# A change to a kernel

A Trainium2 kernel in Tile. Each change is traced through the code before it is run; then its result is given, and at the end why.

## The inputs

From the reference program:

~~~python
D_MODEL = 1024
BATCH = 1
SEQ = 1024
DEPTH = 1
HEAD_DIM = 64
RWKV_HEADS = 8
RWKV_WIDTH = RWKV_HEADS * HEAD_DIM
ATT_HEADS = 8
ATT_WIDTH = ATT_HEADS * HEAD_DIM
IDX_HEADS = 8
IDX_DIM = 64
DECAY_RANK = 64
AAA_RANK = 64
GATE_RANK = 128
MAX_TOPK = 256
Q_BLOCK = 128
ROPE_THETA = 10000.0
D_FF = ((8 * D_MODEL // 3 + 255) // 256) * 256
NORM_EPS = 1e-6
LNX_EPS = 64e-5
RWKV_COLS = 3 * RWKV_WIDTH + DECAY_RANK + AAA_RANK + GATE_RANK
ATT_COLS = 3 * ATT_WIDTH
IDX_COLS = IDX_HEADS * IDX_DIM + IDX_DIM + IDX_HEADS
GATE_COLS = 2 * D_MODEL
IN_COLS = RWKV_COLS + ATT_COLS + IDX_COLS + GATE_COLS
kernel_name = "hybrid_rwkv7_dsa_gated_block"
_drawn_inputs = setup_inputs
def setup_inputs(seed: int = 0) -> dict:
    key = jax.random.key(seed)
    ks = jax.random.split(key, 24)
    nrm = lambda k, shape, s: jax.random.normal(k, shape, jnp.float32) * s
    return {
        "x": jax.random.normal(ks[0], (BATCH, SEQ, D_MODEL), jnp.float32),
        "norm1_g": 1.0 + nrm(ks[1], (D_MODEL,), 0.05),
        "w_in": nrm(ks[2], (D_MODEL, IN_COLS), D_MODEL ** -0.5),
        "tshift_mu": jax.random.uniform(ks[3], (RWKV_COLS,), jnp.float32),
        "w_decay_up": nrm(ks[4], (DECAY_RANK, RWKV_WIDTH), 0.5 * DECAY_RANK ** -0.5),
        "w0": nrm(ks[5], (RWKV_WIDTH,), 0.5),
        "a_up": nrm(ks[6], (AAA_RANK, RWKV_WIDTH), 0.5 * AAA_RANK ** -0.5),
        "a0": nrm(ks[7], (RWKV_WIDTH,), 0.5),
        "g_up": nrm(ks[8], (GATE_RANK, RWKV_WIDTH), GATE_RANK ** -0.5),
        "k_k": 0.85 + nrm(ks[9], (RWKV_WIDTH,), 0.05),
        "k_a": 1.0 + nrm(ks[10], (RWKV_WIDTH,), 0.05),
        "r_k": nrm(ks[11], (RWKV_HEADS, HEAD_DIM), 0.1),
        "lnx_g": 1.0 + nrm(ks[12], (RWKV_WIDTH,), 0.05),
        "lnx_b": nrm(ks[13], (RWKV_WIDTH,), 0.01),
        "w_o_rwkv": nrm(ks[14], (RWKV_WIDTH, D_MODEL), RWKV_WIDTH ** -0.5),
        "w_o_att": nrm(ks[15], (ATT_WIDTH, D_MODEL), ATT_WIDTH ** -0.5),
        "w_out": nrm(ks[16], (D_MODEL, D_MODEL), D_MODEL ** -0.5),
        "norm2_g": 1.0 + nrm(ks[17], (D_MODEL,), 0.05),
        "w_ffn_in": nrm(ks[18], (D_MODEL, 2 * D_FF), D_MODEL ** -0.5),
        "w_ffn_out": nrm(ks[19], (D_FF, D_MODEL), D_FF ** -0.5),
        "normf_g": 1.0 + nrm(ks[20], (D_MODEL,), 0.05),
    }
def setup_inputs(seed=0):
    import zlib
    import numpy as np
    out = dict(_drawn_inputs(seed))
    spreads = {}
    factors = {'w_decay_up': 2.862, 'k_k': 50.771, 'k_a': 2.728, 'lnx_g': 3.531, 'lnx_b': 25.071}
    for name, (base, spread) in spreads.items():
        noise = np.random.default_rng([zlib.crc32(name.encode()), seed]).standard_normal(out[name].shape)
        drawn = base * np.exp(spread * noise) if base else spread * noise
        out[name] = __import__('jax').numpy.asarray(drawn.astype(out[name].dtype))
    for name, factor in factors.items():
        out[name] = (out[name] * factor).astype(out[name].dtype)
    return out
~~~

## The kernel

This version passes the check below. Parts that the changes do not touch are left out, as marked.

~~~python
import math
from collections import deque
from contextlib import ExitStack, nullcontext
import numpy as np
import concourse.bass as bass
import concourse.tile as tile
from concourse import mybir
from concourse._compat import with_exitstack
F32 = mybir.dt.float32
F32R = mybir.dt.float32r
BF16 = mybir.dt.bfloat16
I32 = mybir.dt.int32
I16 = mybir.dt.int16
U16 = mybir.dt.uint16
I8 = mybir.dt.int8
AF = mybir.ActivationFunctionType
ALU = mybir.AluOpType
AX = mybir.AxisListType
D = 1024
# ... lines 20 to 26 stand in the diff
BIG = 1.0e30
CT_R, CT_K, CT_V, CT_WA, CT_GD = 0, 4, 8, 12, 13
CT_Q, CT_AK, CT_AV = 14, 18, 22
CT_IQ, CT_IK = 26, 30
CT_GA, CT_GB = 31, 39
NCT = 47
P_N1, P_N2, P_NF, P_MU, P_W0, P_A0, P_KK, P_KA, P_LG, P_LB, P_RK = 0, 8, 16, 24, 38, 42, 46, 50, 54, 58, 62
# ... lines 34 to 36 left out
def block_kernel(ctx: ExitStack, tc: tile.TileContext, ins: dict, outT: bass.AP, stop=None, dbg=None):
    nc = tc.nc
    V, A, G, T, SY = nc.vector, nc.scalar, nc.gpsimd, nc.tensor, nc.sync
    cp = ctx.enter_context(tc.tile_pool(name="cp", bufs=1))
    wp = ctx.enter_context(tc.tile_pool(name="wp", bufs=2))
    tp = ctx.enter_context(tc.tile_pool(name="tp", bufs=4))
    dp = ctx.enter_context(tc.tile_pool(name="dp", bufs=1, space=bass.MemoryType.DRAM))
    psA = ctx.enter_context(tc.tile_pool(name="psA", bufs=3, space=bass.MemoryType.PSUM))
    psM = ctx.enter_context(tc.tile_pool(name="psM", bufs=5, space=bass.MemoryType.PSUM))
    par = cp.tile([128, NPAR], F32, name="par")
# ... lines 47 to 53 stand in the diff
    V.tensor_scalar(omu, par[:, P_MU:P_MU + 14], -1.0, 1.0, op0=ALU.mult, op1=ALU.add)
    hb = cp.tile([128, 16], F32, name="hb")
    V.tensor_scalar(hb[:, 0:8], par[:, P_W0:P_W0 + 8], 0.5, None, op0=ALU.mult)
    V.tensor_scalar(hb[:, 8:12], par[:, P_KA:P_KA + 4], 0.5, None, op0=ALU.mult)
    V.tensor_scalar(hb[:, 12:16], par[:, P_KA:P_KA + 4], -0.5, 1.0, op0=ALU.mult, op1=ALU.add)
    mhalf = cp.tile([128, 16], F32, name="mhalf")
    V.memset(mhalf, -0.5)
# ... lines 61 to 67 stand in the diff
            for ct, n in ((CT_R, 4), (CT_K, 4), (CT_V, 4), (CT_WA, 1), (CT_GD, 1))}
    d_q = scratch("d_q", [2, 8, 64, HT])
    d_k = scratch("d_k", [4, 4, 64, HT])
    d_v = scratch("d_v", [4, 128, HT])
    d_iq = scratch("d_iq", [2, 8, 64, HT])
    d_ik = scratch("d_ik", [2, 64, HT])
    d_g = scratch("d_g", [16, 128, HT])
    d_h = scratch("d_h", [8, 128, HT])
# ... lines 76 to 81 left out
    def acc():
        return psA.tile([128, HT], F32, tag="acc", name="acc")
    def mix():
        return psM.tile([128, HT], F32, tag="mix", name="mix")
    def tmp():
        return tp.tile([128, HT], F32, tag="tmp", name="tmp")
    def split(hi, lo, x):
        A.activation(hi, x, AF.Copy)
        V.tensor_tensor(lo, x, hi.bitcast(F32), op=ALU.subtract)
# ... lines 91 to 93 left out
    def raw_weights(src, nk=8):
        st = wp.tile([128, nk, 128], F32, tag="wst", name="wst", bufs=3)
        wq[0].dma_start(st, src)
        return st
    def weights(src, nk=8, rush=True, st=None, pool=None):
        with tc.high_priority() if rush else nullcontext():
            if st is None:
                st = raw_weights(src, nk)
            hi, lo = ((pool or wp).tile([128, nk, 128], F32R, tag=tag, name=tag, bufs=8 if pool else None)
                      for tag in ("whi", "wlo"))
            split(hi, lo, st)
        return hi, lo
    def mm3(ps, w, act, nk=8, wk=0, ak=0, tok=None):
        whi, wlo = w
        ahi, alo = act
        tok = slice(0, HT) if tok is None else tok
        for k in range(nk):
            T.matmul(ps, whi[:, wk + k, :], ahi[:, ak + k, tok], start=k == 0, stop=False)
            T.matmul(ps, whi[:, wk + k, :], alo[:, ak + k, tok], start=False, stop=False)
            if k % 2:
                yield 4
        for k in range(nk):
# ... lines 116 to 125 stand in the diff
                                 stop=k == nk - 1 and a is alo)
                    yield len(ks)
    fill = deque()
    credit = [0]
    def pump(n):
        credit[0] += n
        while credit[0] > 0 and fill:
            try:
                credit[0] -= abs(next(fill[0]))
            except StopIteration:
                fill.popleft()
        if not fill:
            credit[0] = 0
    beside = [None]
    def ticks(n, m):
        for i in range(m):
            pump(n * (i + 1) // m - n * i // m)
            next(beside[0], None)
    def run(*gens):
        for g in gens:
            for _ in g:
                pass
    def run_over(gen):
        for n in gen:
            if n < 0:
                pump(-n)
# ... lines 152 to 168 left out
    def act_tiles(pool, tag, tags=None):
        hi, lo = ((tags or (f"{tag}hi", f"{tag}lo"))[i] for i in range(2))
        return (pool.tile([128, 8, HT], F32R, tag=hi, name=f"{tag}hi"),
                pool.tile([128, 8, HT], F32R, tag=lo, name=f"{tag}lo"))
    def opened(side, name, **kw):
        stack = ExitStack()
        return stack, stack.enter_context(tc.tile_pool(name=name, bufs=1, side=side, reuse_waits="tile", **kw))
# ... lines 176 to 178 left out
        def tile(self, shape, dt, tag, name):
            return self.pools[tag].tile(shape, dt, tag=tag, name=name)
    class Rms:
        def __init__(self, h, tok=slice(0, HT)):
            self.h, self.tok, self.n = h, tok, (tok.stop - tok.start) // 128
            self.acc = tp.tile([128, HT], F32, tag="sacc", name="sacc", bufs=2)
            self.parts = [self.acc]
        def add(self, k, last=False):
            n = 128 * self.n
            if k == 0:
                A.activation(self.acc[:, :n], self.h[:, 0, self.tok], AF.Square)
            elif last:
                self.parts.append(tmp())
                A.activation(self.parts[1][:, :n], self.h[:, k, self.tok], AF.Square)
            else:
                sq = tmp()
                A.activation(sq[:, :n], self.h[:, k, self.tok], AF.Square)
                V.tensor_tensor(self.acc[:, :n], self.acc[:, :n], sq[:, :n], op=ALU.add)
        def columns(self, rs2=None):
            n, ps = self.n, self.parts
            sss = [mix() for _ in range(n if len(ps) > 1 else 1)]
            for x in ps:
                for t in range(n):
                    T.matmul(sss[t % len(sss)][:, 2 * t:2 * t + 2], x[:, t * 128:(t + 1) * 128], ones[:, 0:2],
                             start=x is ps[0], stop=x is ps[-1])
            rs = cp.tile([128, 4], F32, tag="rs", name="rs", bufs=1)
            m = len(sss)
            for t, ss in enumerate(sss):
                V.tensor_scalar(rs[:, t:n:m], ss[:, 2 * t:2 * n:2 * m], 1.0 / D, 1e-6, op0=ALU.mult, op1=ALU.add)
            if rs2 is None:
                rs2 = cp.tile([128, 4], F32, tag="rs2", name="rs2", bufs=1)
            G.tensor_tensor(rs2[:, :n], rs[:, :n], mhalf[:, :n], op=ALU.pow)
            self.rs2 = rs2
        def spread(self):
            rb = mix()
            for t in range(self.n):
                T.matmul(rb[:, t * 128:(t + 1) * 128], self.rs2[:, t:t + 1].to_broadcast([128, 128]), ident,
                         start=True, stop=True)
            return rb[:, :128 * self.n]
        def row(self):
            rb = self.spread()
            row = tp.tile([128, HT], F32, tag="sacc", name="row", bufs=2)
            A.activation(row, rb, AF.Copy)
            return row
    def gsplit(hi, lo, x, gcol):
        g = par[:, gcol:gcol + 1]
        A.activation(hi, x, AF.Copy, scale=g)
        V.scalar_tensor_tensor(lo, x, g, hi.bitcast(F32), op0=ALU.mult, op1=ALU.subtract)
# ... lines 227 to 231 left out
    def proj(ct, us, out, off=0):
        w = weights(ins["w_in"][ct])
        for half, u in enumerate(us):
# ... lines 235 to 243 left out
        V.tensor_tensor(y, x, rows[half], op=ALU.mult)
        A.activation(s, y, AF.Copy, scale=omu[:, ct:ct + 1])
# ... lines 246 to 250 left out
    def proj_rwkv(us, pj, groups):
        for g0, n in groups:
            for j in range(n):
                st = stage(pj)
                yield from proj(g0 + j, us, lambda half, ps: shifted(st, half, g0 + j, ps))
                SY.dma_start(d_rw[g0][j], st.rearrange("p h t -> p (h t)"))
    def rope_a(cs, ps, half, off=0, scale=1.0):
# ... lines 258 to 262 left out
    def rope_b(cs, ps, ab, pj, dst, half, off=0, scale=1.0):
        n, t0 = HT - off, half * HT + off
        for i, op in ((1, ALU.subtract), (0, ALU.add)):
# ... lines 266 to 268 left out
            st = stage(pj, F32R)
# ... lines 270 to 273 left out
    def proj_rope(ct, us, pj, cs, dst, scale=1.0, off=0):
        wa, wb = weights(ins["w_in"][ct]), weights(ins["w_in"][ct + 1])
        for half, u in enumerate(us):
# ... lines 277 to 292 left out
    def first(us, xp, pj, cp2, cs):
        hs = [xp[half].tile([128, 8, HT], F32, tag=f"h{half}", name="h") for half in range(2)]
# ... lines 295 to 301 left out
        ws = [tuple(wp.tile([128, 8, 128], F32R, tag=tag, name=tag) for tag in ("whi", "wlo")) for _ in range(2)]
        sqs, raws = [], []
        for half, h in enumerate(hs):
# ... lines 305 to 317 left out
            pss = [acc(), acc()]
# ... lines 319 to 326 left out
            raw = cp2.tile([128, HT], F32, tag=f"raw{half}", name="raw")
            A.activation(raw, pss[0], AF.Copy)
            wa = cp2.tile([128, HT], F32, tag=f"wa{half}", name="wa")
            A.activation(wa, pss[1], AF.Copy)
            raws.append((raw, wa))
        def scale(half):
# ... lines 333 to 336 left out
        def shift():
            st = stage(pj)
# ... lines 339 to 350 left out
    def proj_iq(us, pj, cs, between, sqs, scale, rest, shift, raws):
        off = 256
        sqs[0].columns(rsk[:, 0, :])
        wa = weights(ins["w_in"][CT_IQ], rush=False)
# ... lines 355 to 358 left out
        wb = weights(ins["w_in"][CT_IQ + 1])
        for half, o in enumerate((off, 0)):
# ... lines 361 to 367 left out
        for half in range(2):
# ... lines 369 to 376 left out
    def proj_v(us, pj):
        def flip(raw, half, j):
# ... lines 379 to 381 left out
            st = stage(pj)
            for t in range(4):
                A.activation(st[:, 0, t * 128:(t + 1) * 128], pt[:, t * 128:(t + 1) * 128], AF.Copy,
                             scale=rsk[:, half, t:t + 1])
# ... lines 386 to 388 left out
        for j in range(4):
            def out(half, ps):
                if len(prev) > 1:
                    flip(*prev.pop(0))
                raw = tmp()
                A.activation(raw, ps, AF.Copy)
                prev.append((raw, half, j))
            yield from proj(CT_AV + j, us, out)
# ... lines 397 to 400 left out
    def proj_qk(us, pj, cs):
        for g in range(2):
            yield from proj_rope(CT_AK + 2 * g, us, pj, cs, lambda half: [
                (slice(64 * a, 64 * a + 64), d_k[half][2 * g + a].rearrange("(i e) p t -> i e p t", i=2)) for a in range(2)])
            yield from proj_rope(CT_Q + 2 * g, us, pj, cs, lambda half: [
                (slice(0, 128), d_q[half][:, 4 * g:4 * g + 4])], scale=0.125)
    def proj_gates(half, u, tiles):
        for g in tiles:
            def out(_, ps):
                t = tmp()
                V.tensor_tensor(t, ps, rows[half], op=ALU.mult)
# ... lines 412 to 419 stand in the diff
        wup = p.tile([128, 512], F32, name="wup")
        SY.dma_start(wup, ins["wa_up"])
        gup = p.tile([128, 512], F32, name="gup")
        SY.dma_start(gup, ins["g_up"])
        rmask = p.tile([128, 256], F32, name="rmask")
        SY.dma_start(rmask, ins["rmask"])
        ind16 = p.tile([16, 512], F32R, name="ind16")
        t = tmp()
        SY.dma_start(t[0:16, :], ins["ind16"])
        A.activation(ind16, t[0:16, :], AF.Copy)
        for tag, n in [("wa", 256), ("gd", 256), ("x0", 1024), ("x7", 1024), ("v", 1024), ("x1", 1024), ("x2", 1024),
# ... lines 431 to 436 stand in the diff
        return cmask, wup, gup, rmask, ind, ind16
    def rwkv(half, p, consts, ready=None, ready_y=None):
        cmask, wup, gup, rmask, ind, ind16 = consts
        def t4(tag, shape=(128, 4, 256)):
            return p.tile(list(shape), F32, tag=tag, name=tag)
        for q in range(2 * half, 2 * half + 2):
            c0 = q % 2 * 256
            def load(tag, ct, n):
                t = p.tile([128, n, 256], F32, tag=tag, name=tag)
                (G if q == 0 else SY).dma_start(t, d_rw[ct][:, :, q * 256:(q + 1) * 256].rearrange("c p t -> p c t"))
                return t
            wa = load("wa", CT_WA, 1)[:, 0, :]
            gd = load("gd", CT_GD, 1)[:, 0, :]
            k = load("x0", CT_K, 4)
            r = load("x7", CT_R, 4)
            v = load("v", CT_V, 4)
            pump((64, 36, 24, 34)[q])
            A.activation(wa[0:64, :], wa[0:64, :], AF.Tanh)
            L, ta = t4("x1"), t4("x2")
            for c in range(2):
                pss = [mix(), mix()]
                for e in range(2):
                    ct = 2 * c + e
                    for i, ps in enumerate(pss):
                        half_ = slice(64 * i, 64 * i + 64)
# ... lines 462 to 488 left out
            AR = p.tile([128, 4, 4, 2, 64], F32, tag="AR", name="AR")
            sq = AR.rearrange("p c n s t -> p (c n s t)")[:, 0:1024].rearrange("p (c t) -> p c t", c=4)
# ... lines 491 to 545 left out
            for c in range(2):
                s2 = slice(2 * c, 2 * c + 2)
# ... lines 548 to 558 left out
            bs = p.tile([128, 256], F32, tag="wa", name="bs")
# ... lines 560 to 565 left out
            for c in range(4):
                pr, pa = divmod(c, 2)
                m = p.tile([128, 8, 128], F32, tag=f"x{c}", name="MT")
                pss = [mix(), mix()]
# ... lines 570 to 589 left out
            for pr in range(2):
                n = p.tile([128, 2, 512], F32, tag=f"x{4 + pr}", name="NAT")
                for pa in range(2):
# ... lines 593 to 597 left out
                    with urgent():
                        last = A.activation(n[:, pa, :], ps, AF.Copy)
# ... lines 600 to 638 left out
            both = [(h, pa, 64 - 64 * pa, 64 * pa) for h in range(8) for pa in range(2)]
# ... lines 640 to 667 left out
            def finish(pr, yc, y2):
                pt = mix()
                pg = mix()
# ... lines 671 to 675 left out
                for ct in range(4):
                    A.activation(yT[:, ct, :], pt[:, ct * 128:(ct + 1) * 128], AF.Identity,
                                 scale=par[:, P_LG + ct:P_LG + ct + 1], bias=par[:, P_LB + ct:P_LB + ct + 1])
# ... lines 679 to 682 left out
            for pr in range(2):
                yb = p.tile([128, 2, 512], F32, tag=("P", "x6")[pr], name="yb")
                yc, y2 = yb[:, 0, :], yb[:, 1, :]
                for pa in range(2):
                    c = 2 * pr + pa
                    ba, kb = 64 - 64 * pa, 64 * pa
                    st = sref[0]
                    as_ = [mix(), mix()]
                    for h, ct, ro, hc in hd:
                        T.matmul(as_[h % 2][:, ct * 64:ct * 64 + 64],
                                 AR[ro, ct, c, :, :].rearrange("p s t -> p (s t)"), st[ro, ct, :],
                                 start=True, stop=True)
                    for g in range(2):
# ... lines 696 to 698 left out
                        A.activation(y2.rearrange("p (c g t) -> p c g t", c=4, g=2)[kb:kb + 64, :, g, :],
                                     a4[kb:kb + 64], AF.Copy)
                    pump(6 if half == 0 else 8)
                    ps = mix()
# ... lines 703 to 705 left out
                    A.activation(UV[pr][ba:ba + 64, pa, :], ps[ba:ba + 64, :], AF.Copy, scale=-1.0)
                    if late and pa == 1:
                        finish(*late)
                        late = None
                    else:
                        pump(6 if half == 0 else 8)
                    ps = mix()
# ... lines 713 to 719 stand in the diff
                    if pa == 0:
                        pump(7 if half == 0 else 9)
                py = mix()
                for h, pa, ba, kb in both:
                    hc = hd[h][3]
                    T.matmul(py[kb:kb + 64, hc], MT[2 * pr + pa][:, h, kb:kb + 64], UV[pr][:, pa, hc],
# ... lines 726 to 728 left out
                mn = p.tile([128, 8], F32, tag="mn", name="mn", bufs=2)
                V.tensor_tensor(yc, py, y2, op=ALU.add)
                yh = yc.rearrange("p (h t) -> p h t", h=8)
                V.tensor_reduce(mn, yh, axis=AX.X, op=ALU.add)
                V.tensor_scalar(mn, mn, 1.0 / 64, None, op0=ALU.mult)
                V.tensor_tensor(yh, yh, mn.unsqueeze(2).to_broadcast([128, 8, 64]), op=ALU.subtract)
                A.activation(y2, yc, AF.Square)
                vr = p.tile([128, 8], F32, tag="vr", name="vr", bufs=2)
                V.tensor_reduce(vr, y2.rearrange("p (h t) -> p h t", h=8), axis=AX.X, op=ALU.add)
                V.tensor_scalar(vr, vr, 1.0 / 64, 64e-5, op0=ALU.mult, op1=ALU.add)
                rs = p.tile([128, 8], F32, tag="yrs", name="yrs", bufs=2)
# ... lines 740 to 752 left out
    def masks(bp, p):
        caus = p.tile([128, 128], F32, name="caus")
        bias, kept = {}, {}
        for b in range(8):
            n = (b + 1) * 128
            if b in LATE:
                kept[b] = bp.tile([128, n], F32, name=f"kept{b}")
# ... lines 760 to 764 left out
        bp.tile([128, 16], F32, name="edge")
# ... lines 766 to 802 left out
        V.tensor_scalar(t, si, 31, 0x7fffffff, op0=ALU.arith_shift_right, op1=ALU.bitwise_and)
        V.tensor_tensor(si, si, t, op=ALU.bitwise_xor)
# ... lines 805 to 837 left out
        V.tensor_tensor(top, z, sgn, op=ALU.mult)
# ... lines 839 to 847 left out
        V.tensor_scalar(z, sgn, 32767.5, None, op0=ALU.mult)
# ... lines 849 to 851 left out
        V.tensor_tensor(low, z, sgn, op=ALU.mult)
# ... lines 853 to 867 left out
    def attend(half, p, bias):
        blocks, nk = blocks_of[half], (half + 1) * HT
# ... lines 870 to 890 left out
        def logits(hp, bi, e, kqv, sm):
# ... lines 892 to 896 left out
            last = -NEG
            for ci, (c, w) in enumerate(pieces(n)):
# ... lines 899 to 904 left out
                last = mx[:, ci:ci + 1]
# ... lines 906 to 918 left out
        def values(bi, pts, kqv, py):
            b, v = blocks[bi], kqv[2]
            for j in range(b, -1, -1):
                for e in range(2):
                    T.matmul(py[64 * e:64 * e + 64, bi * 128:(bi + 1) * 128], v[:, j, 64 * e:64 * e + 64],
                             pts[e][j // 4][:, j % 4, :], start=j == b, stop=j == 0)
# ... lines 925 to 928 left out
        def close2(ri, py, hp):
            pb, rb = mix(), None
# ... lines 931 to 954 left out
        def close(closing):
            step, hp, x = closing.pop()
            if step == 2:
                closing.append((3 if half else 4, hp, close2(x, pys[hp], hp)))
            elif step == 3:
                closing.append((4, hp, close3(x, hp)))
            else:
                close4(x, hp)
# ... lines 963 to 1001 left out
    def merge(half, zp, zs):
# ... lines 1003 to 1012 left out
        mt = act_tiles(zp, "m", ("s2", "s3"))
        for d in range(8):
            w = weights(ins["w_o"][d])
            ga, gb = tmp(), tmp()
            SY.dma_start(ga, d_g[half][d])
            SY.dma_start(gb, d_g[half][8 + d])
            pa = acc()
            yield from mm3(pa, w, yt, nk=4)
            V.scalar_tensor_tensor(ga, ga, 1.0, pa, op0=ALU.add, op1=ALU.mult)
            pb = acc()
            yield from mm3(pb, w, yt, nk=4, wk=4, ak=4)
            V.scalar_tensor_tensor(gb, gb, 1.0, pb, op0=ALU.add, op1=ALU.mult)
            V.tensor_tensor(ga, ga, gb, op=ALU.add)
            A.activation(mt[0][:, d, :], ga, AF.Copy, scale=0.5)
            V.scalar_tensor_tensor(mt[1][:, d, :], ga, 0.5, mt[0][:, d, :].bitcast(F32), op0=ALU.mult,
                                   op1=ALU.subtract)
        yield -10
        h = zp.tile([128, 8, HT], F32, tag="s0", name="h")
        load_x(half, h, range(8))
        sq = Rms(h)
        zt = zhi, zlo = act_tiles(zp, "z", ("s1", "s3"))
# ... lines 1034 to 1040 stand in the diff
            else:
                ps = acc()
                yield from mm3(ps, weights(ins["w_out"][d]), mt)
            V.tensor_tensor(h[:, d, :], h[:, d, :], ps, op=ALU.add)
            A.activation(zhi[:, d, :], h[:, d, :], AF.Copy, scale=par[:, P_N2 + d:P_N2 + d + 1])
            SY.dma_start(d_h[half][d], h[:, d, :])
            sq.add(d)
        for d in range(8):
            V.scalar_tensor_tensor(zlo[:, d, :], h[:, d, :], par[:, P_N2 + d:P_N2 + d + 1],
                                   zhi[:, d, :].bitcast(F32), op0=ALU.mult, op1=ALU.subtract)
        zs.extend((zt, sq))
    def mm3_late(pss, ws, act):
        ahi, alo = act
        for ks in (range(7), range(7, 8)):
            for ps, (whi, wlo) in zip(pss, ws):
                for w in (whi, wlo):
                    for k in ks:
                        T.matmul(ps, w[:, k, :], ahi[:, k, :], start=k == 0 and w is whi, stop=False)
                    yield len(ks)
        for ps, (whi, _) in zip(pss, ws):
# ... lines 1061 to 1120 stand in the diff
        yield -22
        rb = sq.spread()
        for k in range(8):
# ... lines 1124 to 1167 stand in the diff
    ctx.enter_context(tc.manual_schedule(engines={mybir.EngineType.PE}))
    su, us = [], []
    for half in (1, 0):
        st, up = opened("left", f"up{half}")
        su.append(st)
        us.insert(0, act_tiles(up, f"u{half}", ("s2", "s3") if half else None))
        if half:
            up1 = up
    sb, bp = opened("right", "bp")
    sc_, cp2 = opened("right", "cs")
    caus, bias, kept = masks(bp, cp2)
    cs = cp2.tile([128, 2, S], F32, name="cs")
    sx = [opened("right", f"xp{half}") for half in range(2)]
    spj, pj = opened("left", "pj")
    run(proj_iq(us, pj, cs, proj_rwkv(us, pj, [(CT_GD, 1)]), *first(us, [p for _, p in sx], pj, cp2, cs)))
    for st, _ in reversed(sx):
        st.close()
    ss, sp = opened("right", "se")
    ss1, sp1 = opened("right", "se1")
# ... lines 1187 to 1191 left out
    with tc.tile_pool(name="se2", bufs=1, side="right", reuse_waits="tile") as sp2:
# ... lines 1193 to 1200 left out
    run(*fill)
    fill.clear()
    fill.append(proj_v(us, pj))
    beside[0] = select(bp, [kept[b] for b in LATE], LATE, 0, bias, None, junkl,
                  lambda n: tmp().bitcast(BF16)[:, :n])
    fill.append(proj_gates(0, us[0], range(16)))
    ss.close()
    sc_.close()
    wq[0] = A
    sr, rp = opened("right", "rw")
    consts = rwkv_consts(rp)
    at0 = []
    def att0():
        spj.close()
        su.pop().close()
        at0.append(opened("right", "at0"))
        gates = proj_gates(1, us[1], range(15))
        for _ in range(16):
            yield next(gates)
# ... lines 1220 to 1226 stand in the diff
        at0[0][0].close()
        sz, zp = opened("left", "zp0")
        zp = Slots({"s0": zp, "s1": zp, "s2": up1, "s3": up1})
        zps.append((sz, zp))
# ... lines 1231 to 1237 stand in the diff
    sr.close()
    with tc.tile_pool(name="at1", bufs=1, side="right", reuse_waits="tile") as ap:
        pump(130)
        for n in attend(1, ap, bias):
            pump(abs(n))
# ... lines 1243 to 1260 stand in the diff
    k = np.zeros((128, 3, 128), np.float32)
    k[:, K_ID] = p == f
    k[:, K_ONE] = 1.0
    k[:, K_CAUS] = np.where(f <= p, 0.0, NEG)
    return k
def _rope():
    inv = (np.float32(1.0) / np.power(np.float32(10000.0), np.arange(32, dtype=np.float32) * np.float32(2.0)
                                      / np.float32(64.0))).astype(np.float32)
    ang = (np.arange(S, dtype=np.float32)[:, None] * inv[None, :]).astype(np.float32).astype(np.float64)
    r = np.zeros((128, 2, S), np.float32)
    r[:, 0] = np.tile(np.cos(ang).T, (4, 1))
    r[:, 1] = np.tile(np.sin(ang).T, (4, 1))
    return r
def _layout(x, norm1_g, w_in, tshift_mu, w_decay_up, w0, a_up, a0, g_up, k_k, k_a, r_k,
            lnx_g, lnx_b, w_o_rwkv, w_o_att, w_out, norm2_g, w_ffn_in, w_ffn_out, normf_g):
    def cols(w):
        k, c = w.shape
        return np.ascontiguousarray(w.reshape(k // 128, 128, c // 128, 128).transpose(2, 1, 0, 3))
# ... lines 1279 to 1283 left out
    def halves(w):
        return w.reshape(D, 2, 4, 2, 32).transpose(0, 1, 3, 2, 4).reshape(D, 512)
    q, k, iq = o_att, o_att + 512, o_idx
    w = np.concatenate([w_in[:, :q], halves(w_in[:, q:q + 512]), halves(w_in[:, k:k + 512]), w_in[:, k + 512:o_idx],
                        halves(w_in[:, iq:iq + 512]), w_in[:, iq + 512:o_gate],
                        np.zeros((D, 56), w_in.dtype), w_in[:, o_gate:]], axis=1)
    a["w_in"] = cols(w)
    a["params"] = np.ascontiguousarray(np.concatenate(
        [vec(v) for v in (norm1_g, norm2_g, normf_g, tshift_mu, w0, a0, k_k, k_a, lnx_g, lnx_b, r_k.reshape(-1))],
        axis=1))
    a["consts"] = _consts()
    a["rope"] = _rope()
    s, t = np.arange(128)[:, None] % 64, np.arange(192)[None, :] % 64
    a["cmask"] = np.where((np.arange(192)[None, :] // 64) == 1, s <= t, s < t).astype(np.float32)
    a["wa_up"] = np.ascontiguousarray(np.concatenate([w_decay_up, a_up], axis=0))
    a["g_up"] = np.ascontiguousarray(g_up)
    a["rmask"] = np.tile((np.arange(256) % 64 != 0).astype(np.float32), (128, 1))
    a["ind"] = (np.arange(128)[:, None] // 64 == np.arange(32)[None, :]).astype(np.float32)
    a["ind16"] = (np.arange(512)[None, :] // 64 == np.arange(16)[:, None] % 8).astype(np.float32)
    a["w_o"] = np.ascontiguousarray(np.concatenate([cols(w_o_rwkv), cols(w_o_att)], axis=2))
    a["w_out"] = cols(w_out)
# ... lines 1305 to 1312 stand in the diff
    from concourse.bass_utils import run_bass_kernel_spmd
    arrays = _layout(**{k: np.asarray(v) for k, v in inputs.items()})
    nc = bacc.Bacc("TRN2", target_bir_lowering=False, num_devices=1)
    ins = {k: nc.dram_tensor(f"in_{k}", v.shape, mybir.dt.from_np(v.dtype), kind="ExternalInput").ap()
           for k, v in arrays.items()}
    out = nc.dram_tensor("out_T", (D, S), F32, kind="ExternalOutput").ap()
    with tile.TileContext(nc) as tc:
        block_kernel(tc, ins, out)
    r = run_bass_kernel_spmd(nc, [{f"in_{k}": v for k, v in arrays.items()}], core_ids=[0])
    got = np.asarray(r.results[0]["out_T"])
    return np.ascontiguousarray(got.T).reshape(1, S, D)
~~~

## The check

Each version is built for the chip and then run in the instruction-level simulator with its race detector on. The run must end, and the outputs must be finite and agree with the reference within bounds. A version can fail by a data race, a semaphore race, a deadlock, NaN or inf, wrong values, a read of memory that it has not written, or a refusal by the build. The simulator fills memory that was never written with NaN and refuses most reads of bytes that still belong to an earlier tile. Tile gives a tile its slot at its first write; tiles of one tag take their slots in the order in which the code first writes them, while other ready work may be reordered; a deadlock over slots is found when the kernel is built. The race detector takes semaphore waits and drains, with what follows from them, as order. Queue order serves between TensorE's matmuls and transposes, except in the row-tile case below; on another engine it does not order a compute instruction's write after an earlier compute instruction's read, whatever the distance. It also counts as data races, when nothing orders them, two engines on one PSUM bank and 32-partition quadrant, reads included; two matmuls from different row tiles of one tiling mode into one bank and quadrant; and two Pool instructions in which different Q7 cores both read or both write the same 16 partitions, the cores being counted from each operand's start partition. A wait on an engine's compute instruction covers its earlier compute instructions. Most reads of SBUF or PSUM bytes last written under another tensor's name are refused, padding included.

## Change 1, to the kernel above

~~~diff
--- before.py
+++ after.py
@@ -20,7 +20,8 @@
 S = 1024
 HT = 512
 NFF = 22
-GROUPS = [(0, 8), (8, 8), (16, 6)]
+EARLY = [(0, 8), (8, 4)]
+JOINT = [(12, 4), (16, 4), (20, 2)]
 TOPK = 256
 C1 = math.exp(-0.5)
 NEG = -3.0e38
@@ -47,7 +48,6 @@
     omu = cp.tile([128, 14], F32, name="omu")
     rsk = cp.tile([128, 2, 4], F32, name="rsk")
     kc = cp.tile([128, 2, 128], F32, name="kc")
-    state = cp.tile([128, 4, 64], F32, tag="S", name="S", bufs=2)
     G.dma_start(kc, ins["consts"][:, 0:2, :])
     ident, ones = kc[:, K_ID, :], kc[:, K_ONE, :]
     A.dma_start(par, ins["params"])
@@ -61,7 +61,7 @@
     widx = cp.tile([128, 8, 8], F32, name="widx")
     halo = cp.tile([128, 14], F32, name="halo")
     smp = ctx.enter_context(tc.tile_pool(name="smp", bufs=1, side="right"))
-    smp.tile([128, 48], F32, name="edge")
+    smp.tile([128, 40], F32, name="edge")
     def scratch(name, shape):
         return [dp.tile(shape, F32, name=f"{name}{h}") for h in range(2)]
     d_rw = {ct: dp.tile([n, 128, S], F32, name=f"d_rw{ct}")
@@ -116,10 +116,9 @@
             T.matmul(ps, wlo[:, wk + k, :], ahi[:, ak + k, tok], start=False, stop=k == nk - 1)
             if k % 4 == 3 or k == nk - 1:
                 yield k % 4 + 1
-    def mm3_last(pss, ws, act, nk, tok=slice(0, HT)):
-        ahi, alo = act
+    def mm3_last(pss, ws, acts, nk, tok=slice(0, HT)):
         for ks in (range(nk - 1), range(nk - 1, nk)):
-            for ps, (whi, wlo) in zip(pss, ws):
+            for ps, (whi, wlo), (ahi, alo) in zip(pss, ws, acts):
                 for w, a in ((whi, ahi), (wlo, ahi), (whi, alo)):
                     for k in ks:
                         T.matmul(ps, w[:, k, :], a[:, k, tok], start=k == 0 and w is whi and a is ahi,
@@ -412,8 +411,7 @@
                 A.activation(t, t, AF.Tanh, scale=0.5)
                 A.dma_start(d_g[half][g], t)
             yield from proj(CT_GA + g, [u], out)
-    V.memset(state, 0.0)
-    sref = [state]
+    sref = [None]
     def rwkv_consts(p):
         ind = p.tile([128, 128], F32, name="ind")[:, 0:32]
         SY.dma_start(ind, ins["ind"])
@@ -431,6 +429,8 @@
                        ("x4", 1024), ("x5", 1024), ("x3", 1024), ("AR", 2048), ("rhs", 512), ("UV0", 1024),
                        ("UV1", 1024), ("BK0", 1024), ("BK1", 1024), ("x6", 1024)]:
             p.tile([128, n], F32, tag=tag, name=tag)
+        sref[0] = p.tile([128, 4, 64], F32, tag="S", name="S", bufs=2)
+        V.memset(sref[0], 0.0)
         cmask = p.tile([128, 192], F32, name="cmask")
         SY.dma_start(cmask, ins["cmask"])
         p.tile([128, 64], F32, name="edge")
@@ -713,7 +713,7 @@
                     for h, ct, ro, hc in hd:
                         T.matmul(ps[ro, ct * 64:ct * 64 + 64], NAT[pr][:, pa, hc], UV[pr][:, pa, hc],
                                  start=True, stop=True)
-                    new = cp.tile([128, 4, 64], F32, tag="S", name="S", bufs=2)
+                    new = p.tile([128, 4, 64], F32, tag="S", name="S", bufs=2)
                     V.tensor_tensor(new, ps[:, 0:256].rearrange("p (c t) -> p c t", c=4), st, op=ALU.add)
                     V.tensor_tensor(new, new, PC[:, :, c:c + 1].to_broadcast([128, 4, 64]), op=ALU.mult)
                     sref[0] = new
@@ -1034,7 +1034,7 @@
         pss = []
         if half == 0:
             pss = [acc(), acc()]
-            yield from mm3_last(pss, [weights(ins["w_out"][d]) for d in range(2)], mt, 8)
+            yield from mm3_last(pss, [weights(ins["w_out"][d]) for d in range(2)], [mt, mt], 8)
         for d in range(8):
             if d < len(pss):
                 ps = pss[d]
@@ -1061,60 +1061,55 @@
             for k in range(8):
                 T.matmul(ps, whi[:, k, :], alo[:, k, :], start=False, stop=k == 7)
             yield 8
-    def ffn_in(f, zs, gi):
+    def ffn_in(half, f, zs, g0, gn):
         z, sq = zs[:2]
-        g0, gn = GROUPS[gi]
         for j in range(gn):
             pg, pu = acc(), acc()
             src = [ins["w_ffn_in"][2 * (g0 + j) + i] for i in range(2)]
-            if gi == j == 0:
+            if g0 + j == 0:
                 ws = [weights(x) for x in src]
                 first_ = mm3_late([pg, pu], ws, z)
                 for i, n in enumerate(first_):
                     yield n
                     if i == 3:
-                        sq.columns()
+                        sq.columns(smp.tile([128, 4], F32, name="rsz") if half == 0 else None)
                 zs.append(sq.row())
                 yield 4
             else:
                 yield from mm3(pg, weights(src[0]), z)
                 yield from mm3(pu, weights(src[1]), z)
-            row = zs[2]
-            x, t = tmp(), tmp()
-            V.tensor_tensor(x, pg, row, op=ALU.mult)
-            A.activation(t, x, AF.Tanh, scale=0.5)
-            V.scalar_tensor_tensor(t, t, 1.0, x, op0=ALU.add, op1=ALU.mult)
-            V.scalar_tensor_tensor(x, pu, 0.5, row, op0=ALU.mult, op1=ALU.mult)
-            V.tensor_tensor(t, t, x, op=ALU.mult)
-            split(f[0][:, j, :], f[1][:, j, :], t)
-    def ffn_out(half, zp, f, gi, sqs=None):
-        gn = GROUPS[gi][1]
-        final = sqs is not None
-        if final:
-            h = zp.tile([128, 8, HT], F32, tag="s1", name="h")
-            sqs.append(Rms(h))
-            for d in range(8):
-                G.dma_start(h[:, d, :], d_h[half][d])
+            x = tmp()
+            swiglu(f, j, pg, pu, zs[2], x, x)
+    def swiglu(f, j, pg, pu, row, x, y):
+        t = tmp()
+        V.tensor_tensor(x, pg, row, op=ALU.mult)
+        A.activation(t, x, AF.Tanh, scale=0.5)
+        V.scalar_tensor_tensor(t, t, 1.0, x, op0=ALU.add, op1=ALU.mult)
+        V.scalar_tensor_tensor(y, pu, 0.5, row, op0=ALU.mult, op1=ALU.mult)
+        V.tensor_tensor(t, t, y, op=ALU.mult)
+        split(f[0][:, j, :], f[1][:, j, :], t)
+    def ffn_out(f, g0, gn, halves):
+        act = {h: tuple(x[:, gn * i:gn * i + gn, :] for x in f) for i, h in enumerate(halves)}
         def w(d):
-            return weights(ins["w_fo1"][d] if final else ins["w_fo0"][gi, d], gn)
-        pss = [acc() for _ in range(1 if final else 2)]
-        yield from mm3_last(pss, [w(d) for d in range(len(pss))], f, gn)
+            return weights(ins["w_fo"][d][:, g0:g0 + gn, :], gn)
+        def add(d, half, ps):
+            t = tmp()
+            SY.dma_start(t, d_h[half][d])
+            V.tensor_tensor(t, t, ps, op=ALU.add)
+            SY.dma_start(d_h[half][d], t)
+        first_ = [(d, half) for d in range(2) for half in halves][:2]
+        ws = {d: w(d) for d in sorted({d for d, _ in first_})}
+        pss = {x: acc() for x in first_}
+        yield from mm3_last(list(pss.values()), [ws[d] for d, _ in first_], [act[h] for _, h in first_], gn)
         for d in range(8):
-            if final:
-                t = h[:, d, :]
-            else:
-                t = tmp()
-                SY.dma_start(t, d_h[half][d])
-            if d < len(pss):
-                ps = pss[d]
-            else:
-                ps = acc()
-                yield from mm3(ps, w(d), f, nk=gn)
-            V.tensor_tensor(t, t, ps, op=ALU.add)
-            if final:
-                sqs[0].add(d)
-            else:
-                SY.dma_start(d_h[half][d], t)
+            for half in halves:
+                ps = pss.get((d, half))
+                if ps is None:
+                    if d not in ws:
+                        ws[d] = w(d)
+                    ps = acc()
+                    yield from mm3(ps, ws[d], act[half], nk=gn)
+                add(d, half, ps)
     def norm_out(half, sq):
         yield -18
         sq.columns()
@@ -1124,44 +1119,136 @@
             u = sq.h[:, k, sq.tok]
             V.scalar_tensor_tensor(u, u, par[:, P_NF + k:P_NF + k + 1], rb, op0=ALU.mult, op1=ALU.mult)
             SY.dma_start(outT[k * 128:(k + 1) * 128, half * HT + sq.tok.start:half * HT + sq.tok.stop], u)
-    def finish_out(half, zp, f):
-        gn = GROUPS[-1][1]
-        h = zp.tile([128, 8, HT], F32, tag="s1", name="h")
-        for d in range(8):
-            G.dma_start(h[:, d, :], d_h[half][d])
-        with tc.tile_pool(name="wf", bufs=8, side="left", reuse_waits="tile") as wf:
-            ws, before = [], None
-            for o in range(0, HT, 256):
-                tok = slice(o, o + 256)
-                sq = Rms(h, tok)
-                if o == 0:
-                    ws = [weights(ins["w_fo1"][d], gn, pool=wf) for d in range(3)]
-                    pss = [acc()[:, :256] for _ in range(3)]
-                    run(mm3_last(pss, ws, f, gn, tok))
-                for d in range(8):
-                    if o == 0 and d < 3:
-                        ps = pss[d]
-                    else:
-                        if o == 0:
-                            ws.append(weights(ins["w_fo1"][d], gn, pool=wf))
-                        ps = acc()[:, :256]
-                        run(mm3(ps, ws[d], f, nk=gn, tok=tok))
-                    V.tensor_tensor(h[:, d, tok], h[:, d, tok], ps, op=ALU.add)
-                    sq.add(d, last=d == 7 and o > 0)
-                    if before is not None and d in (1, 3):
-                        next(before, None)
-                        if d == 3:
-                            run(before)
-                before = norm_out(half, sq)
-                next(before)
-            run(before)
-    def ffn(half, zp, zs, kept):
-        for gi in range(len(GROUPS)):
+    def finish_out(zps, f, g0, gn):
+        whi, wlo = (zps[0].tile([128, 8, gn, 128], F32R, tag=t, name=n) for t, n in (("s0", "fhi"), ("s2", "flo")))
+        hs, ws, before = [], [], None
+        for zp in zps:
+            hs.append(zp.tile([128, 8, HT], F32, tag="s1", name="h"))
+        for half in range(2):
+            for d in range(8):
+                G.dma_start(hs[half][:, d, :], d_h[half][d])
+        def w(d):
+            with tc.high_priority():
+                st = raw_weights(ins["w_fo"][d][:, g0:g0 + gn, :], gn)
+                split(whi[:, d], wlo[:, d], st)
+            ws.append((whi[:, d], wlo[:, d]))
+        for half, tok in ((0, slice(0, HT)), (1, slice(0, 256)), (1, slice(256, HT))):
+            h, n = hs[half], tok.stop - tok.start
+            act = tuple(x[:, gn * half:gn * half + gn, :] for x in f)
+            sq, pss = Rms(h, tok), []
+            if half == 0:
+                for d in range(3):
+                    w(d)
+                pss = [acc() for _ in range(3)]
+                run(mm3_last(pss, ws, [act] * 3, gn, tok))
+            for d in range(8):
+                if d < len(pss):
+                    ps = pss[d]
+                else:
+                    if half == 0:
+                        w(d)
+                    ps = acc()[:, :n]
+                    run(mm3(ps, ws[d], act, nk=gn, tok=tok))
+                V.tensor_tensor(h[:, d, tok], h[:, d, tok], ps, op=ALU.add)
+                sq.add(d, last=d == 7 and tok.stop == HT and half == 1)
+                if before is not None and d in (1, 3):
+                    next(before, None)
+                    if d == 3:
+                        run(before)
+            before = norm_out(half, sq)
+            next(before)
+        run(before)
+    def early(half, zp, zs):
+        for g0, gn in EARLY:
             f = act_tiles(zp, "f", ("s2", "s0"))
-            yield from ffn_in(f, zs, gi)
-            if gi < len(GROUPS) - 1:
-                yield from ffn_out(half, zp, f, gi)
-        kept.append(f)
+            yield from ffn_in(half, f, zs, g0, gn)
+            if half and (g0, gn) == EARLY[-1]:
+                yield 0
+            yield from ffn_out(f, g0, gn, [half])
+    def f32(x):
+        return x.bitcast(F32)
+    def combined(zps, z0, z1, jp):
+        def pool(op, o, a, b):
+            G.tensor_tensor(o, f32(a), f32(b), op=op)
+        def recon(z, k):
+            t = jp.tile([128, HT], F32, tag="t", name="t", bufs=3)
+            pool(ALU.add, t, z[0][:, k, :], z[1][:, k, :])
+            return t
+        def put(t, k, x):
+            split(t[0][:, k, :], t[1][:, k, :], x)
+        ts = [zps[0].tile([128, 2, 4, HT], F32R, tag=t, name=n) for t, n in (("s0", "t1"), ("s2", "t2"))]
+        ts.append(jp.tile([128, 2, 4, HT], F32R, name="t4"))
+        t1, t2, t4 = ((t[:, 0], t[:, 1]) for t in ts)
+        for k in range(4):
+            a, b = recon(z0, k), recon(z1, k)
+            pool(ALU.subtract, a, b, a)
+            c = recon(z1, k + 4)
+            pool(ALU.subtract, c, c, a)
+            put(t1, k, a)
+            d = recon(z0, k + 4)
+            pool(ALU.subtract, d, d, c)
+            put(t2, k, c)
+            put(t4, k, d)
+            yield
+        for k in range(4):
+            b, c = recon(z1, k), recon(z1, k + 4)
+            pool(ALU.subtract, c, c, b)
+            put(z1, k, c)
+            yield
+        def half_(z, i):
+            return tuple(x[:, 4 * i:4 * i + 4, :] for x in z)
+        yield {"11": half_(z0, 0), "21": half_(z0, 1), "22": half_(z1, 1), "t3": half_(z1, 0),
+               "t1": t1, "t2": t2, "t4": t4}
+    def joint_in(f, gn, i, j, bs, rows_, jp):
+        def pool(op, o, a, b):
+            G.tensor_tensor(o, a, b, op=op)
+        with tc.high_priority():
+            g, u = (raw_weights(ins["w_ffn_in"][2 * j + e]) for e in range(2))
+            wa, wb = ([wp.tile([128, 8, 128], F32R, tag=t, name=t) for t in ("whi", "wlo")] for _ in range(2))
+            wc = [jp.tile([128, 8, 128], F32R, tag=t, name=t) for t in ("wchi", "wclo")]
+            wd = [jp.tile([128, 4, 128], F32R, tag=t, name=t) for t in ("wdhi", "wdlo")]
+            s1 = jp.tile([128, 4, 128], F32, tag="s1", name="s1")
+            g1, g2, u1, u2 = g[:, 0:4], g[:, 4:8], u[:, 0:4], u[:, 4:8]
+            split(wa[0], wa[1], g)
+            pool(ALU.add, s1, u1, u2)
+            pool(ALU.subtract, u1, g1, u1)
+            pool(ALU.subtract, g1, s1, g1)
+            pool(ALU.subtract, g2, g2, g1)
+            split(wb[0][:, 0:4], wb[1][:, 0:4], g1)
+            split(wb[0][:, 4:8], wb[1][:, 4:8], s1)
+            split(wc[0], wc[1], u)
+            split(wd[0], wd[1], g2)
+        def mm(ps, w, o, b, first_):
+            bhi, blo = bs[b]
+            for k in range(4):
+                T.matmul(ps, w[0][:, o + k, :], bhi[:, k, :], start=first_ and k == 0, stop=False,
+                         skip_group_check=not first_)
+                T.matmul(ps, w[0][:, o + k, :], blo[:, k, :], start=False, stop=False, skip_group_check=not first_)
+            for k in range(4):
+                T.matmul(ps, w[1][:, o + k, :], bhi[:, k, :], start=False, stop=k == 3, skip_group_check=not first_)
+        def t():
+            return jp.tile([128, HT], F32, tag="t", name="t", bufs=3)
+        pa, pb, pc = acc(), mix(), mix()
+        mm(pa, wa, 0, "11", True)
+        p1, r2, r3 = t(), t(), t()
+        A.activation(p1, pa, AF.Copy)
+        mm(pb, wb, 0, "t2", True)
+        V.tensor_tensor(r2, p1, pb, op=ALU.add)
+        mm(pc, wb, 4, "t1", True)
+        mm(pb, wc, 0, "t3", False)
+        V.tensor_tensor(r3, p1, pb, op=ALU.add)
+        V.tensor_tensor(r3, r3, pc, op=ALU.add)
+        mm(pa, wa, 4, "21", False)
+        x0, y0 = tmp(), tmp()
+        mm(pb, wc, 4, "t4", False)
+        V.tensor_tensor(y0, p1, pb, op=ALU.add)
+        swiglu(f, i, pa, y0, rows_[0], x0, y0)
+        mm(pc, wd, 0, "22", False)
+        V.tensor_tensor(r2, r2, pc, op=ALU.add)
+        swiglu(f, gn + i, r2, r3, rows_[1], r2, r3)
+    def joint(zps, f, g0, gn, bs, rows_, jp):
+        for i in range(gn):
+            joint_in(f, gn, i, g0 + i, bs, rows_, jp)
     def chain(*gens):
         for g in gens:
             yield from g
@@ -1220,7 +1307,7 @@
         yield from blend(attend(0, at0[0][1], bias), gates, 8, 7)
     fill.append(att0())
     rwkv(0, rp, consts)
-    zps, z0, f0 = [], [], []
+    zps, z0 = [], []
     def ready():
         run(*fill)
         fill.clear()
@@ -1231,7 +1318,7 @@
         m = merge(0, zp, z0)
         next(m)
         zps.append(m)
-        fill.append(chain(proj_gates(1, us[1], range(15, 16)), m, ffn(0, zp, z0, f0)))
+        fill.append(chain(proj_gates(1, us[1], range(15, 16)), m, early(0, zp, z0)))
     rwkv(1, rp, consts, ready, lambda: next(zps[1]))
     wq[0] = SY
     sz0, zp0 = zps[0]
@@ -1243,18 +1330,36 @@
         run(*fill)
         fill.clear()
     sb.close()
-    (sz1, zp1), z1, f1, sq0 = opened("right", "zp1"), [], [], []
-    fill.append(ffn_out(0, zp0, f0[0], 2, sq0))
+    (sz1, zp1), z1 = opened("right", "zp1"), []
     run_over(merge(1, zp1, z1))
-    run(*fill)
-    fill.append(ffn(1, zp1, z1, f1))
-    pump(100)
-    run_over(norm_out(0, sq0[0]))
-    run(*fill)
+    with tc.tile_pool(name="jp", bufs=1, side="right", reuse_waits="tile") as jp:
+        both = [zp0, zp1]
+        build, steps, after = None, 0, None
+        for i, n in enumerate(early(1, zp1, z1)):
+            if i == 40:
+                build = combined(both, z0[0], z1[0], jp)
+            if n == 0:
+                after = i
+            if after is not None:
+                if steps < 8 and (i - after) % 6 == 1:
+                    steps += 1
+                    next(build)
+            elif build is not None and steps < 4 and i % 24 == 0:
+                steps += 1
+                next(build)
+        for _ in range(8 - steps):
+            next(build)
+        bs = next(build)
+        rows_ = [z0[1].row(), z1[2]]
+        for g0, gn in JOINT:
+            f = act_tiles(zp1, "f", ("s2", "s0"))
+            joint(both, f, g0, gn, bs, rows_, jp)
+            if (g0, gn) != JOINT[-1]:
+                run(ffn_out(f, g0, gn, [0, 1]))
+        finish_out(both, f, *JOINT[-1])
+    sz1.close()
     sz0.close()
     su.pop().close()
-    finish_out(1, zp1, f1[0])
-    sz1.close()
 def _consts():
     i = np.arange(128)
     p, f = i[:, None], i[None, :]
@@ -1305,8 +1410,7 @@
     wi = cols(w_ffn_in)
     a["w_ffn_in"] = np.ascontiguousarray(np.stack([wi[:NFF], wi[NFF:]], axis=1).reshape(2 * NFF, 128, 8, 128))
     wo = cols(w_ffn_out)
-    a["w_fo0"] = np.ascontiguousarray(np.stack([wo[:, :, 0:8], wo[:, :, 8:16]], axis=0))
-    a["w_fo1"] = np.ascontiguousarray(wo[:, :, 16:22])
+    a["w_fo"] = wo
     return a
 def kernel(**inputs):
     import concourse.bacc as bacc
~~~

### Trace

**Step 1. The hunks.**
- Constants: `EARLY` covers f-tiles 0–11 and `JOINT` 12–21; 12+4+4+2 = 22 = `NFF`.
- `state` leaves `cp`; tag `"S"`, bufs=2, moves to `rp` with its memset.
- `smp` edge shrinks from 48 to 40 floats; `rsz` [128,4] is added.
- `mm3_last` takes one activation pair per PSUM tile.
- `ffn_in` takes `half, g0, gn`; `swiglu` is factored out; `ffn_out` takes a list of halves.
- `finish_out` serves both halves, with weights in `s0`/`s2` of `zp0`.
- `combined`, `joint_in` and `joint` are new: pool `jp`, seven products in place of eight, PSUM `pa` (acc), `pb`, `pc` (mix).
- The tail opens `jp` and interleaves `combined` with `early(1)`.
- The host packs `w_fo` whole.

**Step 2. State.** Is `S` written before its first read? `V.memset(sref[0], 0.0)` in `rwkv_consts` precedes `rwkv(0, …)`, and `new = p.tile(... tag="S")` uses the same `rp`. Two slots hold `st` and `new`. `sr.close()` follows `rwkv(1)`, after which nothing printed reads the state.

**Step 3. `mm3_last`.** For `nk`=2 the passes are range(1) and range(1,2). `start` needs k==0, `w is whi`, `a is ahi`, and `ahi` is now bound per triple; `stop` falls on k=1 with `alo`. One start and one stop per bank.

**Step 4. `ffn_out`.** With `halves=[1]`, `first_` = (0,1),(1,1): two accs of three, two weight pairs in two slots. With [0,1], `first_` = (0,0),(0,1), so one weight pair. `act` slices 0–3 and 4–7 for gn=4, matching `f` slots `i` and `gn+i`. `cols(w_ffn_out)` is [8,128,22,128], so `[d][:, g0:g0+gn, :]` fits [128,gn,128]. The `d_h` read, add and write go through DRAM tiles, whose order Tile tracks.

**Step 5. The algebra.** Let z11, z21 be half 0's k 0–3 and 4–7, and z12, z22 those of half 1. `combined` yields t1 = z12−z11, t2 = z22−t1, t4 = z21−t2, t3 = z22−z12. In `joint_in`, `split(wa…, g)` precedes the in-place changes; then s1 = u1+u2, u1 ← g1−u1, g1 ← s1−g1 and g2 ← g2−(s1−g1).
- `pa` = g1·z11 (copied to p1), later + g2·z21: gate of half 0.
- r2 = p1 + (s1−g1)·t2.
- `pb` adds (g1−u1)·t3; r3 = p1 + pb + s1·t1. This is u1·z12+u2·z22.
- `pb` adds u2·t4; y0 = p1 + pb gives u1·z11+u2·z21, as t4 carries the opposite sign from the usual term.
- `pc` adds (g2−s1+g1)·z22; r2 + pc is gate of half 1.

All four agree with the direct products. `wb` offsets 0 and 4 hold s1−g1 and s1; `wc` offsets 0 and 4 hold g1−u1 and u2.

**Step 6. PSUM reuse.** Could a continued product overwrite? The PSUM page of the Trainium skill says a matmul without the first flag adds where the written bit is set, and a vector or scalar read does not change bits. Each tile owns its bank, and only `first_ and k == 0` clears, so `start=False` accumulates over the whole 512 columns. The read-then-write pairs (p1 against `pa`, r2 against `pb`, r3 against `pb` and `pc`) are on one tile each, so Tile adds waits. Each vector instruction has at most one PSUM tensor input: r2's is `pb`, the later r2's is `pc`, and `swiglu` takes `pa` with an SBUF row. The Pool operations touch only SBUF, all from partition 0.

**Step 7. When z1 is altered.** `put(z1, k, c)` overwrites k 0–3. Can it precede `ffn_in` of half 1 in the code? Yields of `early(1)`: 11 for j=0, 84 for j=1–7, so 0–94; `ffn_out` with gn=8 gives 12+36, so 95–142; four more j give 48, 143–190; `yield 0` is i=191. The first four steps fall at 48, 72, 96, 120. Steps five to eight need `after`, at 192, 198, 204, 210, inside the last `ffn_out` (30 yields). No other yield is 0. The ninth `next` returns the dictionary. First-loop steps only read z1. This closes at `if half and (g0, gn) == EARLY[-1]`.

**Step 8. Slots.** t1 and t2 take `s0`, `s2` of `zp0`, last held by half 0's `f`, finished at `run(*fill)` before `sb.close()`. z0 stays in `s1` and `s3`. `finish_out` puts weights in `s0`, `s2` and h in `s1`, all after the last joint use; `f` is in `s2`, `s0` of `zp1`, apart from its `s1`.

Tag `t`, three slots: a, b, c, then d; `put(t1, k, a)` is written before d, so a's slot frees without needing d. In `joint_in` p1, r2, r3 fill three, and the next p1 waits only for y0. Tag `whi` has two slots, taken by wa and wb; the next wa waits for `mm(pc, wb, 4, …)` and the next wb for `mm(pa, wa, 4, …)`, which need nothing later. `wd` and `wc` have one slot each, freed by earlier PE work. `wst`: the next u waits for u or g, whose last readers, `split(wc…, u)` and `split(wd…, g2)`, need nothing later. No cycle appears.

**Step 9. Rows.** `z0[1].row()` reads `rs2`, now `rsz`, which `columns` wrote in full (n=4) and no later tile shares. Tag `sacc`: row of half 1 takes one slot; the new row takes that of half 1's accumulator, dead after `columns`. In `finish_out` the third `Rms` needs the first released; `next(before)` at d=1 of the second does that.

**Step 10. Space in the tail.** up1 32768, zp0 32768, zp1 65536: 131072. jp: t4 16384, t 6144, wc 8192, wd 4096, s1 2048: 36864. wp: 12288+16384 = 28672. tp: 8192+4096 = 12288. Sum 208896. Printed `cp` tiles padded to 32 bytes: par 288 (66 columns, if nothing follows `P_RK`), omu 64, rsk 32, kc 1024, hb 64, mhalf 64, widx 256, halo 64, rs 32, rs2 32: 1920. smp: 160+32 = 192, unchanged. Total 211008. The SBUF page gives about 208 KiB usable: about 1,800 bytes remain, fewer than the 2048 that `S` gave back. Tiles in unseen lines cannot be counted.

**Step 11. `finish_out` and closing.** `whi[:, d]` is [128,2,128], matching `st`; slices 0–1 and 2–3 of `f` serve the two halves. Each h is filled in all eight d by `G.dma_start` before its adds. Right side: `jp`, then `sz1`; left: `sz0`, then up1. Stack order holds.

**Step 12. Weighing.** No fault was found. Space is the tightest matter, fitting on the printed lines, and `skip_group_check` rests on the builder accepting it. The riskiest new access is the in-place `put(z1, k, c)`, closed by the cap `steps < 4` and the `yield 0` gate. Rounding from the sums and differences is small, since every one is split again into hi and lo. The forecast is a pass.

Verdict before the run: it passes the check (chance of passing: 80 in 100).

### Result

The version passed the check. It also gave the right result on a Trainium2 chip.

## Why change 1 passed

A near version deadlocked:

~~~text
DeadlockException: Deadlock detected!
Tile rsz_11890 (needed by I-11898, InstTensorTensor from kernel.py::210) is waiting for a slot of tag 'rsz' (without tag= or offset=, a tile's tag is its name) of pool 'smp' (bufs=1); all of that tag's slots are held by rsz_8077.
Tile whi_12010 (needed by I-12012, InstActivation from kernel.py::90) is waiting for a slot of tag 'whi' (without tag= or offset=, a tile's tag is its name) of pool 'wp' (bufs=2); all of that tag's slots are held by whi_11939, whi_11969.
[cut]
~~~

From that version to this one (the hunks that bear on the fault; 6 others are left out):

~~~diff
--- before.py
+++ after.py
@@ -1062,5 +1062,5 @@
                 T.matmul(ps, whi[:, k, :], alo[:, k, :], start=False, stop=k == 7)
             yield 8
-    def ffn_in(f, zs, g0, gn):
+    def ffn_in(half, f, zs, g0, gn):
         z, sq = zs[:2]
         for j in range(gn):
@@ -1073,5 +1073,5 @@
                     yield n
                     if i == 3:
-                        sq.columns(smp.tile([128, 4], F32, tag="rsz", name="rsz", bufs=1))
+                        sq.columns(smp.tile([128, 4], F32, name="rsz") if half == 0 else None)
                 zs.append(sq.row())
                 yield 4
@@ -1162,5 +1162,7 @@
         for g0, gn in EARLY:
             f = act_tiles(zp, "f", ("s2", "s0"))
-            yield from ffn_in(f, zs, g0, gn)
+            yield from ffn_in(half, f, zs, g0, gn)
+            if half and (g0, gn) == EARLY[-1]:
+                yield 0
             yield from ffn_out(f, g0, gn, [half])
     def f32(x):
@@ -1331,13 +1335,20 @@
     with tc.tile_pool(name="jp", bufs=1, side="right", reuse_waits="tile") as jp:
         both = [zp0, zp1]
-        build = None
-        for n, step in enumerate(early(1, zp1, z1)):
-            if n == 60:
+        build, steps, after = None, 0, None
+        for i, n in enumerate(early(1, zp1, z1)):
+            if i == 40:
                 build = combined(both, z0[0], z1[0], jp)
-            if build is not None and n % 16 == 12 and n < 130:
+            if n == 0:
+                after = i
+            if after is not None:
+                if steps < 8 and (i - after) % 6 == 1:
+                    steps += 1
+                    next(build)
+            elif build is not None and steps < 4 and i % 24 == 0:
+                steps += 1
                 next(build)
-        bs = None
-        while not isinstance(bs, dict):
-            bs = next(build)
+        for _ in range(8 - steps):
+            next(build)
+        bs = next(build)
         rows_ = [z0[1].row(), z1[2]]
         for g0, gn in JOINT:
~~~

The easiest place to break is the statistic column of half 0. `early(0)` writes it, yet `rows_ = [z0[1].row(), z1[2]]` reads it again after all of `early(1)`. Half 1 calls `columns` in between. The line that keeps this right is `sq.columns(smp.tile([128, 4], F32, name="rsz") if half == 0 else None)`: half 1 falls back on `rs2` of `cp`, so nothing needs half 0's slot.

The near version gave both halves `tag="rsz", bufs=1`. Its message says `rsz_11890` waits for the slot held by `rsz_8077`. The waiting `InstTensorTensor` is likely the `ALU.pow` write in `columns`. The slot is free only after half 0's late `spread` matmul, which stands on the manually ordered PE queue behind half 1's `spread`, and that one needs `rsz_11890`. The `whi` wait likely follows: two pairs are held by matmuls queued behind it. The slot rule comes from the message, the order from the code.

A second hazard lay in the near loop: `n % 16 == 12` gives steps at 60, 76, 92, 108 and 124, and, if its `combined` (not printed) was as here, the fifth rewrites `z1` before f-tiles 8–11 read it (not run). The cap `steps < 4`, which holds until `yield 0`, prevents that here.

The trace in hindsight. Step 9 decided it: `rsz` is one that "no later tile shares", though the `half == 0` condition that makes this true was not quoted. Step 7 closed the other real risk. Its counts hold: 95, 48 and 48 yields, the gate at 191, steps at 48, 72, 96, 120 and then 192, 198, 204, 210.

Step 5's identities hold, since `pc` already carries s1·t1 when `wd` is added. Step 10's 211008 bytes recount, but rested on left-out lines for other tiles and for `NPAR`. The result settles that space, and the doubt whether the builder takes `skip_group_check`.

To carry over. When a change reads an earlier phase's statistic again after a later phase, check that the later phase does not write a tile of the same one-slot tag before that read. When it rewrites an operand in place, count the yields up to the last original read.
